# Three-layer decoder with gated recurrence, dilated attention and a hybrid mixer

A Trainium2 kernel in Tile, and a series of changes to it. Each change is traced through the code, then its result is given.

The kernel keeps 512 tokens as eight feature-major [128, 512] tiles and passes them through a gated linear recurrence, dilated attention and a convolution-recurrence hybrid, each followed by a feed-forward block, then a per-layer embedding and a final norm. Weights arrive by DMA into `raw` tiles and are split into high and low F32R halves, so that each weight product takes three matmuls, mostly through `mm3`. All PSUM tiles share tag "ps" with eight one-bank slots, and most SBUF tiles share tag "t" with 57 slots. Python generators, merged by `weave`, `chain` and `with_norm`, fix the order in which the code writes instructions for the PE, vector, scalar and GpSimd engines. Tracked tile accesses and slot releases supply the semaphores that order the engines.

## The inputs

The reference program's inputs, by name, type and shape:

~~~text
x: float32 [1, 512, 1024]
norm_mix: float32 [2, 1024]
norm_ffn: float32 [2, 1024]
hgrn_w_in: float32 [1, 1024, 4096]
hgrn_lb_logits: float32 [3, 1024]
hgrn_out_norm: float32 [1, 128]
hgrn_w_out: float32 [1, 1024, 1024]
attn_w_qkv: float32 [1, 1024, 4608]
attn_w_out: float32 [1, 1536, 1024]
ffn_w_in: float32 [2, 1024, 5632]
ffn_w_down: float32 [2, 2816, 1024]
final_norm: float32 [1024]
p_2: float32 [1, 1, 512, 256]
g_mix_2: float32 [1, 1024]
w_in_2: float32 [1, 1024, 7168]
conv4_w_2: float32 [1, 4, 1024]
conv4_b_2: float32 [1, 1024]
w_rg_r_2: float32 [1, 4, 256, 256]
b_rg_r_2: float32 [1, 4, 256]
w_rg_i_2: float32 [1, 4, 256, 256]
b_rg_i_2: float32 [1, 4, 256]
lru_lambda_2: float32 [1, 1024]
conv3_w_2: float32 [1, 3, 1024]
w_out_2: float32 [1, 1024, 1024]
g_ffn_2: float32 [1, 1024]
w_gate_up_2: float32 [1, 1024, 5632]
w_down_2: float32 [1, 2816, 1024]
g_ple_2: float32 [1, 1024]
w_ple_gate_2: float32 [1, 1024, 1024]
w_ple_2: float32 [1, 256, 1024]
g_final_2: float32 [1024]
~~~

## The kernel

This version passes the check below.

~~~python
from contextlib import ExitStack
import concourse.bass as bass
import concourse.tile as tile
from concourse import mybir
from concourse._compat import with_exitstack
F32 = mybir.dt.float32
F32R = mybir.dt.float32r
U8 = mybir.dt.uint8
AF = mybir.ActivationFunctionType
ALU = mybir.AluOpType
AX = mybir.AxisListType
P = 128
T = 512
NB = T // P
D = 1024
KD = D // P
DFF = 2816
KF = DFF // P
EPS = 1e-6
NEG = -1e30
HEADS = 8
DILS = (1, 4, 16)
ASCALE = 128 ** -0.5
_VEC = {}
_nv = 0
for _name, _n in (
    ("norm_mix", 16), ("norm_ffn", 16), ("lb", 24), ("final_norm", 8), ("g_mix", 8),
    ("conv4_w", 32), ("conv4_b", 8), ("b_r", 8), ("b_i", 8), ("lam", 8), ("conv3_w", 24),
    ("g_ffn", 8), ("g_ple", 8), ("g_final", 8), ("out_norm", 1),
):
    _VEC[_name] = (_nv, _n)
    _nv += _n
NVEC = _nv
def weave(*gens):
    live = [[g[0], g[2] if len(g) > 2 else 0.5, g[1]] for g in gens]
    while live:
        e = min(live, key=lambda e: e[1] / e[2])
        if next(e[0], live) is live:
            live.remove(e)
        e[1] += 1
def run(gen, steps=None):
    if steps is None:
        for _ in gen:
            pass
    else:
        for _ in range(steps):
            next(gen, None)
def until(gen, steps):
    for _ in range(steps):
        yield next(gen)
def chain(*gens):
    for g in gens:
        yield from g
@with_exitstack
def model(ctx: ExitStack, tc: tile.TileContext, a: dict, out: bass.AP):
    nc = tc.nc
    const = ctx.enter_context(tc.tile_pool(name="const", bufs=1))
    wp = ctx.enter_context(tc.tile_pool(name="wp", bufs=1))
    act = ctx.enter_context(tc.tile_pool(name="act", bufs=1))
    sm = ctx.enter_context(tc.tile_pool(name="sm", bufs=1))
    psp = ctx.enter_context(tc.tile_pool(name="psp", bufs=8, space=bass.MemoryType.PSUM))
    V, S, G, PE = nc.vector, nc.scalar, nc.gpsimd, nc.tensor
    def t2k(dt=F32, name="t"):
        return act.tile([P, T], dt, tag="t", name=name, bufs=57)
    def small(n, tag, bufs=2):
        return sm.tile([P, n], F32, tag=tag, name=tag, bufs=bufs)
    def psum(name="ps"):
        return psp.tile([P, T], F32, tag="ps", name=name)
    def f(x):
        return x.bitcast(F32)
    vec = const.tile([P, NVEC], F32, name="vec")
    nc.sync.dma_start(vec, a["vec"])
    h = [t2k(name="h") for _ in range(KD)]
    raw0 = [wp.tile([P, KD * P], F32, tag="raw", name="raw", bufs=3) for _ in range(2)]
    for k in range(KD):
        if k % 4 == 0:
            for i in range(2):
                c = slice(k * P, (k + 4) * P)
                nc.sync.dma_start(raw0[i][:, c], a["hgrn_fq"][0, :, i * KD * P + k * P:i * KD * P + (k + 4) * P])
                if i == 0 and k == 0:
                    nc.sync.dma_start(h[0], a["xT"][0])
        if k:
            nc.sync.dma_start(h[k], a["xT"][k])
    pin = tc.keep_in_program_order
    def par(name, i=0, n=1):
        o = _VEC[name][0] + i
        return vec[:, o:o + n]
    ident = const.tile([P, P], F32, name="ident")
    nc.sync.dma_start(ident, a["ident"])
    masks = const.tile([P, 7, 64], F32, name="masks")
    nc.sync.dma_start(masks, a["hmask"])
    ones = const.tile([P, P], F32, name="ones")
    G.memset(ones, 1.0)
    nhalf = const.tile([P, NB], F32, name="nhalf")
    G.memset(nhalf, -0.5)
    def weights(src, n, shape):
        size = shape[0] * shape[1]
        raw = wp.tile([P, n * size], F32, tag="raw", name="raw", bufs=3)
        if len(src.shape) == 3:
            nc.sync.dma_start(raw.rearrange("p (n x) -> p n x", n=n), src.rearrange("n p x -> p n x"))
        else:
            nc.sync.dma_start(raw, src)
        got = []
        for i in range(n):
            x = raw[:, i * size:(i + 1) * size]
            hi = wp.tile([P, size], F32R, tag="hi", name="whi", bufs=4)
            S.copy(hi, x)
            lo = wp.tile([P, size], F32R, tag="lo", name="wlo", bufs=4)
            V.tensor_sub(lo, x, f(hi))
            got.append([t.rearrange("p (k m) -> p k m", k=shape[0]) for t in (hi, lo)])
        return got
    def mm3(ps, wh, wl, xh, xl, start, stop):
        PE.matmul(ps, wh, xh, start=start, stop=False)
        PE.matmul(ps, wh, xl, start=False, stop=False)
        PE.matmul(ps, wl, xh, start=False, stop=stop)
    def group(items, xs, *cuts):
        n = len(xs)
        at = (0, *cuts, n)
        for lo, hi in zip(at[:-1], at[1:]):
            for ps, w in items:
                for k in range(lo, hi):
                    per = n // (len(w) // 2)
                    wh, wl = w[2 * (k // per):2 * (k // per) + 2]
                    mm3(ps, wh[:, k % per], wl[:, k % per], xs[k][0], xs[k][1], k == 0, k == n - 1)
                    yield
    def split(src, name="u"):
        hi = t2k(F32R, name + "h")
        S.copy(hi, src)
        lo = t2k(F32R, name + "l")
        V.tensor_sub(lo, src, f(hi))
        return hi, lo
    def split_scaled(src, scale, name="u", pin=lambda x: x):
        hi = t2k(F32R, name + "h")
        pin(S.activation(hi, src, AF.Copy, scale=scale))
        lo = t2k(F32R, name + "l")
        pin(V.scalar_tensor_tensor(lo, src, scale, f(hi), op0=ALU.mult, op1=ALU.subtract))
        return hi, lo
    def rstd_of(ss, n, tag, width):
        ms = small(width, tag + "m")
        V.tensor_scalar(ms, ss, 1.0 / n, EPS, op0=ALU.mult, op1=ALU.add)
        r = small(width, tag + "r")
        G.tensor_tensor(r, ms, nhalf[:, :width], op=ALU.pow)
        return r
    class Norm:
        def __init__(self, gains=None):
            self.gains, self.u, self.acc, self.pre, self.acc2 = gains, [], None, None, None
        def feed(self, k, x):
            self.part(k, x)
            self.square(x, k)
        def part(self, k, x):
            if self.gains is not None:
                self.u.append(split_scaled(x, self.gains[:, k:k + 1]))
        def add_square(self, acc, x, scale=1.0):
            sq = t2k(name="sq")
            S.activation(sq, x, AF.Square, scale=scale)
            if acc is None:
                return sq
            n = t2k(name="acc")
            V.tensor_add(n, acc, sq)
            return n
        def square(self, x, k):
            self.acc = self.add_square(self.acc, x)
            if self.pre is not None:
                self.acc2 = self.add_square(self.acc2, x, self.pre[:, k:k + 1])
        def total(self, acc):
            ps = psum("psn")
            for b in range(NB):
                PE.matmul(ps[:, b:b + 1], acc[:, b * P:(b + 1) * P], ones[:, 0:1], start=True, stop=True)
            return ps[:, 0:NB]
        def diag(self, r):
            dg = t2k(name="dg")
            for b in range(NB):
                V.tensor_scalar(dg[:, b * P:(b + 1) * P], ident, r[:, b:b + 1], None, op0=ALU.mult)
            return dg
        def mean(self):
            self.r = rstd_of(self.total(self.acc), D, "rms", NB)
            if self.pre is not None:
                v = small(NB, "rms_v")
                V.tensor_mul(v, self.total(self.acc2), self.r)
                v2 = small(NB, "rms_v2")
                V.tensor_mul(v2, v, self.r)
                r2 = rstd_of(v2, D, "rms2", NB)
                rr = small(NB, "rms_rr")
                V.tensor_mul(rr, self.r, r2)
                self.dg1, self.r = self.r, rr
            self.dg = self.diag(self.r)
        def spread(self, keep=True):
            ps = psum("psR")
            PE.matmul(ps, ones, self.dg, start=True, stop=True)
            if keep:
                self.R = t2k(name="R")
                S.copy(self.R, ps)
            else:
                self.R = ps
    def with_norm(gen, norm, wait=20, more=7):
        run(gen, wait)
        norm.mean()
        run(gen, more)
        norm.spread()
        run(gen)
    def add_to(hs, k, ps, nxt=None):
        n = t2k(name="h")
        V.tensor_add(n, hs[k], ps)
        hs[k] = n
        if nxt:
            nxt.feed(k, n)
    def scaled(ps, by, name):
        t = t2k(name=name)
        V.tensor_mul(t, ps, by)
        return t
    def hgrn(nxt):
        nm = Norm(par("norm_mix", 0, 8))
        w = [[wp.tile([P, KD * P], F32R, tag=t, name="w" + t, bufs=4) for t in ("hi", "lo")] for _ in range(2)]
        def part(i, k):
            c = slice(k * P, (k + 4) * P)
            pin(S.copy(w[i][0][:, c], raw0[i][:, c]))
            pin(V.tensor_sub(w[i][1][:, c], raw0[i][:, c], f(w[i][0][:, c])))
        for k in range(KD):
            if k % 4 == 0:
                part(0, k)
            nm.u.append(split_scaled(h[k], par("norm_mix", k), pin=pin))
            if k % 4 == 0:
                part(1, k)
        u = nm.u
        w = [[t.rearrange("p (k m) -> p k m", k=KD) for t in x] for x in w]
        ps2 = psum("psf"), psum("psq")
        run(group(list(zip(ps2, w)), u, *range(1, KD)))
        for k in range(KD):
            nm.square(h[k], k)
        lg = [par("lb", 8 * i, 8) for i in range(3)]
        mx = small(8, "lbm", 1)
        pin(V.tensor_max(mx, lg[0], lg[1]))
        mx2 = small(8, "lbm2", 1)
        V.tensor_max(mx2, mx, lg[2])
        e = small(24, "lbe", 1)
        for i in range(3):
            V.tensor_sub(e[:, 8 * i:8 * i + 8], lg[i], mx2)
        e2 = small(24, "lbe2", 1)
        S.activation(e2, e, AF.Exp)
        den = small(8, "lbd", 1)
        V.tensor_add(den, e2[:, 0:8], e2[:, 8:16])
        den2 = small(8, "lbd2", 1)
        V.tensor_add(den2, den, e2[:, 16:24])
        rec = small(8, "lbr", 1)
        V.reciprocal(rec, den2)
        lb = small(8, "lb", 1)
        V.tensor_mul(lb, e2[:, 0:8], rec)
        c2 = small(8, "c2", 1)
        V.tensor_scalar(c2, lb, -0.5, 0.5, op0=ALU.mult, op1=ALU.add)
        c1 = small(8, "c1", 1)
        V.tensor_add(c1, lb, c2)
        nc2 = small(8, "nc2", 1)
        V.tensor_scalar(nc2, c2, -1.0, None, op0=ALU.mult)
        mask4 = const.tile([P, 7, 256], U8, name="mask4")
        vals, gates, yTs = {}, {}, {}
        ys = [None] * HEADS
        def values(c):
            pss = [psum(f"psv{b}") for b in range(NB)]
            for kh in range(2):
                w = weights(a["hgrn_i"][c, kh], 2, (2, T))
                for k in range(4 * kh, 4 * kh + 4):
                    hi, lo = w[k // 2 % 2]
                    for b in range(NB):
                        uh, ul = (x[:, b * P:(b + 1) * P] for x in u[k])
                        PE.matmul(pss[b], uh, hi[:, k % 2, :], start=k == 0, stop=False)
                        PE.matmul(pss[b], uh, lo[:, k % 2, :], start=False, stop=False)
                        PE.matmul(pss[b], ul, hi[:, k % 2, :], start=False, stop=k == KD - 1)
                        yield
            for b in range(NB):
                v = t2k(name="v")
                S.activation(v, pss[b], AF.Copy, scale=nm.r[:, b:b + 1])
                vals[c, b] = v
        def right(x, m):
            return x.rearrange("p (n two m) -> p n two m", two=2, m=m)[:, :, 1, :]
        def left(x, m):
            return x.rearrange("p (n two m) -> p n two m", two=2, m=m)[:, :, 0, :]
        def front(hd, psf, psq):
            f1 = scaled(psf, nm.R, "f1")
            th = t2k(name="th")
            S.activation(th, f1, AF.Tanh, scale=0.5)
            fg = t2k(name="fg")
            V.tensor_scalar(fg, th, c2[:, hd:hd + 1], c1[:, hd:hd + 1], op0=ALU.mult, op1=ALU.add)
            kB = t2k(name="kB")
            V.tensor_scalar(kB, th, nc2[:, hd:hd + 1], c2[:, hd:hd + 1], op0=ALU.mult, op1=ALU.add)
            q1 = scaled(psq, nm.R, "q1")
            q = t2k(name="q")
            S.activation(q, q1, AF.Silu)
            return q, kB, fg
        heads = {}
        def head_qf(hd, done=True):
            w = weights(a["hgrn_fq"][hd], 2, (KD, P))
            psf = psum("psf")
            yield from group([(psf, w[0])], u)
            psq = psum("psq")
            yield from group([(psq, w[1])], u)
            heads[hd] = front(hd, psf, psq) if done else (psf, psq)
        def grow(A, kB, tot, m):
            n = T // (2 * m)
            tv = tot.rearrange("p (n two) -> p n two", two=2)
            V.tensor_mul(right(A, m), right(A, m), tv[:, :, 0:1].to_broadcast([P, n, m]))
            V.tensor_mul(left(kB, m), left(kB, m), tv[:, :, 1:2].to_broadcast([P, n, m]))
        def head_scores(hd):
            q, kB, fg = heads.pop(hd)
            ps = psum("psd")
            for b in range(NB):
                c = slice(b * P, (b + 1) * P)
                PE.matmul(ps[:, c], kB[:, c], q[:, c], start=True, stop=True)
            sc = t2k(name="sc")
            V.tensor_mul(sc.rearrange("p (b t) -> p b t", b=NB), ps.rearrange("p (b t) -> p b t", b=NB),
                         ident.unsqueeze(1).to_broadcast([P, NB, P]))
            A = t2k(name="A")
            V.tensor_mul(A, q, fg)
            yield
            tot = fg
            m = 1
            for lv in range(7):
                ps = psum("psl")
                for b in range(NB):
                    c = slice(b * P, (b + 1) * P)
                    PE.matmul(ps[:, b * 64:(b + 1) * 64].rearrange("p (n m) -> p n m", m=m), kB[:, c],
                              right(A[:, c], m), start=True, stop=True)
                grow(A, kB, tot, m)
                nt = sm.tile([P, T // (2 * m)], F32, tag=f"tot{lv}", name=f"tot{lv}", bufs=2)
                V.tensor_mul(nt, tot[:, 0::2], tot[:, 1::2])
                tot = nt
                V.copy_predicated(right(sc, m), mask4[:, lv].rearrange("p (n m) -> p n m", m=m),
                                  ps[:, 0:256].rearrange("p (n m) -> p n m", m=m))
                m *= 2
                yield
            psa = psum("psa")
            for i, (s, t) in enumerate(((0, 1), (2, 3))):
                PE.matmul(psa[:, i * P:(i + 1) * P], kB[:, s * P:(s + 1) * P], A[:, t * P:(t + 1) * P],
                          start=True, stop=True)
            grow(A, kB, tot, m)
            sa = act.tile([P, 2 * P], F32, tag="sa", name="sa", bufs=2)
            S.copy(sa, psa[:, 0:2 * P])
            yield
            psb = psum("psb")
            for s in range(2):
                PE.matmul(psb[:, s * 256:(s + 1) * 256], kB[:, s * P:(s + 1) * P], A[:, 256:512],
                          start=True, stop=True)
            sb = t2k(name="sb")
            S.copy(sb, psb)
            heads[hd] = sc, sa, sb
            yield
        def head_out(hd):
            sc, sa, sb = heads.pop(hd)
            c, o = divmod(hd, 4)
            vv = [vals[c, b][:, o * P:(o + 1) * P] for b in range(NB)]
            ps = psum("pso")
            def parts(t):
                got = [(sc[:, t * P:(t + 1) * P], t)]
                if t in (1, 3):
                    got.append((sa[:, (t // 2) * P:(t // 2 + 1) * P], t - 1))
                if t >= 2:
                    for s in range(2):
                        got.append((sb[:, s * 256 + (t - 2) * P:s * 256 + (t - 1) * P], s))
                return got
            ss = small(NB, "oss")
            sq = t2k(name="osq")
            for t in range(NB):
                got = parts(t)
                for i, (w, s) in enumerate(got):
                    PE.matmul(ps[:, t * P:(t + 1) * P], w, vv[s], start=i == 0, stop=i == len(got) - 1)
                yield
            for t in range(NB):
                S.activation(sq[:, t * P:(t + 1) * P], ps[:, t * P:(t + 1) * P], AF.Square, accum_out=ss[:, t:t + 1])
            rs = rstd_of(ss, P, "on", NB)
            y = t2k(name="y")
            V.tensor_mul(y.rearrange("p (b v) -> p b v", b=NB), ps.rearrange("p (b v) -> p b v", b=NB),
                         rs.unsqueeze(2).to_broadcast([P, NB, P]))
            yield
            yield
            pt = psum("pst")
            for b in range(NB):
                PE.transpose(pt[:, b * P:(b + 1) * P], y[:, b * P:(b + 1) * P], ident)
            yT = t2k(name="yT")
            S.activation(yT, pt, AF.Copy, scale=par("out_norm"))
            yTs[hd] = yT
            merge(hd)
            yield
        def gate(hd):
            w = weights(a["hgrn_g"][hd], 1, (KD, P))
            ps = psum("psg")
            yield from group([(ps, w[0])], u)
            g1 = scaled(ps, nm.R, "g1")
            gs = t2k(name="gs")
            S.activation(gs, g1, AF.Silu)
            gates[hd] = gs
            merge(hd)
        def merge(hd):
            if hd in yTs and hd in gates:
                z = t2k(name="z")
                V.tensor_mul(z, yTs.pop(hd), gates.pop(hd))
                ys[hd] = split(z, "y")
        qf2 = head_qf(2)
        with_norm(chain(head_qf(1, False), until(qf2, 14)), nm, 16, 6)
        heads[0] = front(0, *ps2)
        heads[1] = front(1, *heads[1])
        pin(V.tensor_copy(mask4.rearrange("p l (b x) -> p l b x", b=NB), masks.unsqueeze(2).to_broadcast([P, 7, NB, 64])))
        weave((head_scores(0), 11), (head_scores(1), 11, 1.0),
              (chain(qf2, values(0), head_qf(3), values(1)), 82))
        weave((head_scores(2), 11), (head_scores(3), 11, 1.0), (chain(head_out(0), head_out(1)), 14),
              (chain(head_qf(4), head_qf(5), gate(0), gate(1)), 48))
        weave((head_scores(4), 11), (head_scores(5), 11, 1.0), (chain(head_out(2), head_out(3)), 14),
              (chain(head_qf(6), head_qf(7), gate(2), gate(3)), 48))
        weave((head_scores(6), 11), (head_scores(7), 11, 1.0), (chain(head_out(4), head_out(5)), 14),
              (chain(*[gate(i) for i in range(4, 8)]), 32))
        last = chain(head_out(6), head_out(7))
        items = []
        for mp in range(2):
            w = weights(a["hgrn_out"][mp], 2, (KD, P))
            items += [(psum("psm"), w[i]) for i in range(2)]
        class Ys:
            def __len__(self):
                return KD
            def __getitem__(self, k):
                return ys[k]
        weave((group(items, Ys(), KD - 2), 32), (last, 19))
        for m in range(4):
            add_to(h, m, items[m][0], nxt)
        for mp in range(2, 4):
            w = weights(a["hgrn_out"][mp], 2, (KD, P))
            for i in range(2):
                ps = psum("psm")
                run(group([(ps, w[i])], ys))
                add_to(h, 2 * mp + i, ps, nxt)
    def ffn(hs, nm, w_in, w_down, nxt, between=None):
        u = nm.u
        hid = []
        def hidden(psg, psu):
            g1 = scaled(psg, nm.R, "g1")
            gs = t2k(name="gs")
            S.activation(gs, g1, AF.Silu)
            u1 = scaled(psu, nm.R, "u1")
            z = t2k(name="hid")
            V.tensor_mul(z, u1, gs)
            hid.append(z)
        items = []
        for j in range(2):
            w = weights(a[w_in][j], 2, (KD, P))
            items += [(psum("psgu"), w[i]) for i in range(2)]
        with_norm(group(items, u, 4), nm)
        for j in range(2):
            hidden(items[2 * j][0], items[2 * j + 1][0])
        first = {}
        for j in range(2, KF):
            w = weights(a[w_in][j], 2, (KD, P))
            psg, psu = psum("psg"), psum("psu")
            run(group([(psg, w[0])], u))
            run(group([(psu, w[1])], u))
            if j == KF - 1:
                for k in range(2):
                    first[k] = split(hid[k], "hd")
            hidden(psg, psu)
        due = []
        for mh in range(2):
            pss = [psum(f"psd{i}") for i in range(4)]
            w = {}
            for k in range(KF):
                if k % 4 == 0:
                    n = min(2, (KF - k) // 2)
                    got = weights(a[w_down][mh, k // 2:k // 2 + n], n, (2, T))
                    for i in range(n):
                        w[k // 2 + i] = got[i]
                hi, lo = w[k // 2]
                xh, xl = first.pop(k, None) or split(hid[k], "hd")
                for m in range(4):
                    c = slice(m * P, (m + 1) * P)
                    mm3(pss[m], hi[:, k % 2, c], lo[:, k % 2, c], xh, xl, k == 0, k == KF - 1)
                if due and k % 3 == 2:
                    add_to(hs, *due.pop(0), nxt)
            due += [(4 * mh + m, pss[m]) for m in range(4)]
            if mh == 0:
                for k in range(2):
                    first[k] = split(hid[k], "hd")
                if between:
                    between()
        for m, ps in due:
            add_to(hs, m, ps)
        for m, _ in due:
            nxt.part(m, hs[m])
        for m, _ in due:
            nxt.square(hs[m], m)
    def attention(nm, nxt):
        ropes = const.tile([P, 2, T], F32, name="ropes")
        pin(nc.sync.dma_start(ropes, a["rope"]))
        amask = const.tile([P, 3, P], F32, name="amask")
        pin(nc.sync.dma_start(amask, a["amask"]))
        maskr = const.tile([P, 3, P], F32R, name="maskr")
        pin(S.copy(maskr, amask))
        identr = const.tile([P, P], F32R, name="identr")
        pin(S.copy(identr, ident))
        u = nm.u
        def order(x, dil):
            return x.rearrange("p (j r) -> p r j", r=dil)
        def roped(ps, dil, name):
            t1 = t2k(name="t1")
            V.tensor_mul(t1, ps, cs[0])
            t2 = t2k(name="t2")
            V.tensor_mul(t2[0:64], ps[64:128], cs[1][64:128])
            V.tensor_mul(t2[64:128], ps[0:64], cs[1][0:64])
            o = t2k(name=name)
            V.tensor_add(o.rearrange("p (r j) -> p r j", r=dil), order(t1, dil), order(t2, dil))
            return o
        cs, qk, pr, st = [], {}, {}, {}
        def pair(j):
            w = weights(a["attn_qk"][j], 2, (KD, P))
            return [(psum("psqk"), w[i]) for i in range(2)]
        def rope_pair(j, items):
            qk[j] = roped(items[0][0], DILS[j // 4], "Q"), roped(items[1][0], DILS[j // 4], "K")
        def pairs(g):
            for j in range(4 * g, 4 * g + 4):
                items = pair(j)
                yield from group(items, u)
                rope_pair(j, items)
        def by_head(x):
            return x.rearrange("p (h s) -> p h s", h=4)
        def scores(g):
            for b in range(NB):
                st[g, b] = sm.tile([P, 2, 4], F32, tag=f"st{g}{b}", name=f"st{g}{b}")
                units = [(b, 0 if g < 2 else 2)] + ([(b - 1, 1)] if g == 0 and b else [])
                pss = []
                for s, mk in units:
                    ps = psum("pss")
                    PE.matmul(by_head(ps), identr, maskr[:, mk].unsqueeze(1).to_broadcast([P, 4, P]),
                              start=True, stop=False)
                    for i in range(4):
                        q, k = qk[4 * g + i]
                        PE.matmul(ps[:, i * P:(i + 1) * P], q[:, b * P:(b + 1) * P], k[:, s * P:(s + 1) * P],
                                  start=False, stop=i == 3)
                    pss.append(ps)
                    yield
                m, l = st[g, b][:, 0, :], st[g, b][:, 1, :]
                V.reduce_max(m, by_head(pss[0]), axis=AX.X)
                if len(units) > 1:
                    m2 = small(4, "mx2")
                    V.reduce_max(m2, by_head(pss[1]), axis=AX.X)
                    V.tensor_max(m, m, m2)
                nb = small(4, "nb")
                V.tensor_scalar(nb, m, -ASCALE, None, op0=ALU.mult)
                ls = [l] + [small(4, "l2") for _ in units[1:]]
                for (s, _), ps, ll in zip(units, pss, ls):
                    p = t2k(name="prob")
                    for i in range(4):
                        S.activation(p[:, i * P:(i + 1) * P], ps[:, i * P:(i + 1) * P], AF.Exp, scale=ASCALE,
                                     bias=nb[:, i:i + 1], accum_out=ll[:, i:i + 1])
                    pr.setdefault((g, b), []).append((s, p))
                if len(units) > 1:
                    V.tensor_add(l, l, ls[1])
        ctok = {}
        def stats():
            nat = {}
            for w in range(2):
                for g, dil in enumerate(DILS):
                    ps = psum("psst")
                    for b in range(NB):
                        PE.transpose(ps[0:4, b * P:(b + 1) * P], st[g, b][:, w, :], ident)
                    nat[w, g] = t2k(name="nat")[0:4]
                    S.copy(nat[w, g].rearrange("p (j r) -> p j r", r=dil), ps[0:4].rearrange("p (r j) -> p j r", r=dil))
                    yield
            top = t2k(name="top")[0:4]
            V.tensor_max(top, nat[0, 0], nat[0, 1])
            V.tensor_max(top, top, nat[0, 2])
            den = t2k(name="den")[0:4]
            for g in range(3):
                V.tensor_sub(nat[0, g], nat[0, g], top)
                S.activation(nat[0, g], nat[0, g], AF.Exp, scale=ASCALE)
                V.tensor_mul(nat[1, g], nat[1, g], nat[0, g])
            V.tensor_add(den, nat[1, 0], nat[1, 1])
            V.tensor_add(den, den, nat[1, 2])
            for _ in range(12):
                yield
            ps = psum("psc")
            for w in range(2):
                for g, dil in enumerate(DILS):
                    x = nat[0, g] if w == 0 else den
                    if dil > NB:
                        y = t2k(name="nato")[0:4]
                        S.copy(y.rearrange("p (r j) -> p r j", r=dil), order(x, dil))
                        x, dil = y, 1
                    x = order(x, dil)
                    for b in range(NB):
                        c = 4 * (12 * w + NB * g + b)
                        xx = x[:, b, :] if dil == NB else x[:, 0, b * P:(b + 1) * P]
                        PE.transpose(ps[:, c:c + 4], xx, ident[0:4, 0:4])
                    yield
            rec = small(48, "rec", 1)
            V.reciprocal(rec, ps[:, 48:96])
            ct = small(48, "ctok", 1)
            V.tensor_mul(ct, ps[:, 0:48], rec)
            ctok[0] = ct
        vt = {}
        def values():
            for hp in range(6):
                w = weights(a["attn_v"][hp], 2, (KD, P))
                for i in range(2):
                    hd = 2 * hp + i
                    dil = DILS[hd // 4]
                    ps = psum("psv")
                    yield from group([(ps, w[i])], u)
                    vf = t2k(name="vf")
                    V.tensor_mul(vf.rearrange("p (r j) -> p r j", r=dil), order(ps, dil), order(nm.R, dil))
                    late.append((hd, vf))
                    if len(late) > 1:
                        turn()
            turn()
        late = []
        def turn():
            hd, vf = late.pop(0)
            pt = psum("psvt")
            for b in range(NB):
                PE.transpose(pt[:, b * P:(b + 1) * P], vf[:, b * P:(b + 1) * P], ident)
            v = t2k(name="vt")
            S.copy(v, pt)
            vt[hd] = v
        os = [None] * 12
        def outs(g):
            dil = DILS[g]
            pts = {}
            for b in range(NB):
                for s, p in pr.pop((g, b)):
                    x = t2k(name="pn")
                    c = ctok[0][:, (g * NB + b) * 4:(g * NB + b) * 4 + 4]
                    V.tensor_mul(by_head(x), by_head(p), c.unsqueeze(2).to_broadcast([P, 4, P]))
                    pt = psum("pspt")
                    for i in range(4):
                        PE.transpose(pt[:, i * P:(i + 1) * P], x[:, i * P:(i + 1) * P], ident)
                    y = t2k(name="pT")
                    S.copy(y, pt)
                    pts.setdefault(b, []).append((s, y))
                    yield
            for i in range(4):
                ps = psum("pso")
                v = vt.pop(4 * g + i)
                for b in range(NB):
                    for n, (s, y) in enumerate(pts[b]):
                        PE.matmul(ps[:, b * P:(b + 1) * P], v[:, s * P:(s + 1) * P],
                                  y[:, i * P:(i + 1) * P], start=n == 0, stop=n == len(pts[b]) - 1)
                src = ps.rearrange("p (r j) -> p j r", r=dil)
                oh = t2k(F32R, "oh")
                S.copy(oh.rearrange("p (j r) -> p j r", r=dil), src)
                ol = t2k(F32R, "ol")
                V.tensor_sub(ol.rearrange("p (j r) -> p j r", r=dil), src, f(oh).rearrange("p (j r) -> p j r", r=dil))
                os[4 * g + i] = oh, ol
                yield
        items = pair(0) + pair(1)
        with_norm(group(items, u, 4), nm)
        for i in range(2):
            cs.append(t2k(name="cs"))
            V.tensor_mul(cs[i], ropes[:, i, :], nm.R)
        for j in range(2):
            rope_pair(j, items[2 * j:2 * j + 2])
        for j in range(2, 4):
            items = pair(j)
            run(group(items, u))
            rope_pair(j, items)
        weave((pairs(1), 64), (scores(0), 7))
        weave((pairs(2), 64), (scores(1), 4))
        vg = values()
        sg = chain(scores(2), stats(), outs(0), outs(1))
        run(vg, 3)
        weave((vg, 93), (sg, 4 + 24 + 11 + 8))
        class Os:
            def __len__(self):
                return 12
            def __getitem__(self, k):
                return os[k]
        items = []
        for m in range(2):
            w = weights(a["attn_out"][m], 2, (6, P))
            items.append((psum("psm"), w[0] + w[1]))
        weave((group(items, Os(), 8), 24), (outs(2), 10))
        for m in range(2):
            add_to(h, m, items[m][0], nxt)
        for m in range(2, KD):
            w = weights(a["attn_out"][m], 2, (6, P))
            ps = psum("psm")
            run(group([(ps, w[0] + w[1])], os))
            add_to(h, m, ps, nxt)
    def hybrid_norm():
        gg = small(8, "gg", 1)
        V.tensor_mul(gg, par("final_norm", 0, 8), par("g_mix", 0, 8))
        n = Norm(gg)
        n.pre = par("final_norm", 0, 8)
        return n
    def hybrid(n1, nxt):
        lam = par("lam", 0, 8)
        ab = small(8, "sp_a", 1)
        pin(V.tensor_scalar(ab, lam, -1.0, None, op0=ALU.mult))
        V.tensor_tensor(ab, ab, lam, op=ALU.min)
        z = small(8, "sp_z", 1)
        pin(S.activation(z, ab, AF.Exp))
        d = small(8, "sp_d", 1)
        V.tensor_scalar(d, z, 2.0, None, op0=ALU.add)
        V.reciprocal(d, d)
        w = small(8, "sp_w", 1)
        V.tensor_mul(w, z, d)
        w2 = small(8, "sp_w2", 1)
        V.tensor_mul(w2, w, w)
        s = small(8, "sp_s", 1)
        G.memset(s, 2.0 / 17)
        for n in (15, 13, 11, 9, 7, 5, 3, 1):
            V.tensor_mul(s, s, w2)
            V.tensor_scalar(s, s, 2.0 / n, None, op0=ALU.add)
        V.tensor_mul(s, s, w)
        neg = small(8, "sp_n", 1)
        V.tensor_scalar(neg, lam, -1.0, 0.0, op0=ALU.mult, op1=ALU.max)
        sp2 = small(8, "sp2", 1)
        V.tensor_add(sp2, s, neg)
        V.tensor_scalar(sp2, sp2, 2.0, None, op0=ALU.mult)
        sp4 = small(8, "sp4", 1)
        V.tensor_scalar(sp4, sp2, -2.0, None, op0=ALU.mult)
        hb = small(16, "hb", 1)
        V.tensor_scalar(hb[:, 0:8], par("b_r", 0, 8), 0.5, None, op0=ALU.mult)
        V.tensor_scalar(hb[:, 8:16], par("b_i", 0, 8), 0.5, None, op0=ALU.mult)
        u = n1.u
        fac = {}
        def stream(name, c):
            w = weights(a["w2_" + name][c], 2, (KD, P))
            return [(psum("ps_" + name), w[i]) for i in range(2)]
        def go(name, c):
            items = stream(name, c)
            run(group(items, u))
            return [ps for ps, _ in items]
        xc, us, hs = {}, {}, {}
        def padded(name):
            xp = act.tile([P, T + 4], F32, tag="xp", name=name, bufs=2)
            G.memset(xp[:, 0:4], 0.0)
            return xp
        def rnn_in(c, pss):
            for i in range(2):
                j = 2 * c + i
                xp = padded("xp")
                V.tensor_mul(xp[:, 4:T + 4], pss[i], fac["R"])
                y = t2k(name="xc")
                V.tensor_scalar(y, xp[:, 4:T + 4], par("conv4_w", 24 + j), par("conv4_b", j),
                                op0=ALU.mult, op1=ALU.add)
                for k in range(3):
                    V.scalar_tensor_tensor(y, xp[:, 1 + k:T + 1 + k], par("conv4_w", 8 * k + j), y,
                                           op0=ALU.mult, op1=ALU.add)
                xc[j] = y
                us[j] = split(y, "xc")
        def gates(c):
            w = weights(a["w2_rg"][c], 2, (2, 2 * P))
            tg = []
            for which in range(2):
                hi, lo = w[which]
                for i in range(2):
                    ps = psum("ps_rg")
                    for k in range(2):
                        cc = slice(i * P, (i + 1) * P)
                        mm3(ps, hi[:, k, cc], lo[:, k, cc], us[2 * c + k][0], us[2 * c + k][1], k == 0, k == 1)
                    t = t2k(name="tg")
                    j = 2 * c + i
                    S.activation(t, ps, AF.Tanh, scale=0.5, bias=hb[:, 8 * which + j:8 * which + j + 1])
                    tg.append(t)
            tps, das = [], []
            for i in range(2):
                j = 2 * c + i
                tp = t2k(name="tp")
                S.activation(tp, tg[i], AF.Tanh, scale=sp2[:, j:j + 1], bias=sp2[:, j:j + 1])
                tps.append(tp)
                da = t2k(name="da")
                S.activation(da, tg[i], AF.Exp, scale=sp4[:, j:j + 1], bias=sp4[:, j:j + 1])
                das.append(da)
            for i in range(2):
                S.activation(tps[i], tps[i], AF.Sqrt, scale=0.25)
            for i in range(2):
                j = 2 * c + i
                gx = t2k(name="gx")
                V.scalar_tensor_tensor(gx, tg[2 + i], 1.0, xc.pop(j), op0=ALU.add, op1=ALU.mult)
                V.scalar_tensor_tensor(tps[i], das[i], 1.0, tps[i], op0=ALU.add, op1=ALU.mult)
                V.tensor_mul(gx, gx, tps[i])
                hs[j] = t2k(name="hs")
                V.tensor_tensor_scan(hs[j], das[i], gx, 0.0, op0=ALU.mult, op1=ALU.add)
                us.pop(j)
        def conv_in(pc, px, c):
            got = []
            for i in range(2):
                j = 2 * c + i
                c1 = scaled(pc[i], fac["RS"], "c1")
                xp = padded("cx")
                V.tensor_mul(xp[:, 4:T + 4], px[i], c1)
                y = t2k(name="cv")
                V.tensor_scalar(y, xp[:, 4:T + 4], par("conv3_w", 16 + j), None, op0=ALU.mult)
                for k in range(2):
                    V.scalar_tensor_tensor(y, xp[:, 2 + k:T + 2 + k], par("conv3_w", 8 * k + j), y,
                                           op0=ALU.mult, op1=ALU.add)
                V.tensor_mul(y, y, fac["R"])
                got.append(y)
            return got
        ms = [None] * 8
        x2 = []
        rx0, cc0 = stream("rnn_x", 0), stream("conv_c", 0)
        g = chain(group(rx0 + cc0, u, 4))
        run(g, 20)
        n1.mean()
        run(g, 9)
        n1.spread()
        run(g)
        fac["R"] = n1.R
        R = n1.R
        fac["RS"] = t2k(name="RS")
        V.tensor_mul(fac["RS"], fac["R"], fac["R"])
        rx1, cx0 = stream("rnn_x", 1), stream("conv_x", 0)
        g = group(rx1 + cx0, u)
        n1.dg = n1.diag(n1.dg1)
        run(g, 16)
        n1.spread()
        R1 = n1.R
        run(g)
        rnn_in(0, [ps for ps, _ in rx0])
        pc = [ps for ps, _ in cc0]
        px = [ps for ps, _ in cx0]
        rnn_in(1, [ps for ps, _ in rx1])
        for c in range(4):
            cv = conv_in(pc, px, c)
            pb = go("conv_b", c)
            for i in range(2):
                V.tensor_mul(cv[i], pb[i], cv[i])
            gates(c)
            pg = go("gate_conv", c)
            for i in range(2):
                g1 = scaled(pg[i], fac["R"], "g1")
                S.activation(g1, g1, AF.Tanh, scale=0.5)
                V.scalar_tensor_tensor(cv[i], g1, 1.0, cv[i], op0=ALU.add, op1=ALU.mult)
            if c < 2:
                rnn_in(c + 2, go("rnn_x", c + 2))
            py = go("rnn_y", c)
            yr = []
            for i in range(2):
                y1 = scaled(py[i], fac["R"], "y1")
                S.activation(y1, y1, AF.Gelu_apprx_tanh)
                V.tensor_mul(y1, y1, hs.pop(2 * c + i))
                yr.append(y1)
            pr = go("gate_rnn", c)
            for i in range(2):
                g1 = scaled(pr[i], fac["R"], "g2")
                S.activation(g1, g1, AF.Tanh, scale=0.5)
                V.scalar_tensor_tensor(yr[i], g1, 1.0, yr[i], op0=ALU.add, op1=ALU.mult)
                m = t2k(name="mg")
                V.tensor_add(m, yr[i], cv[i])
                V.tensor_scalar(m, m, 0.5, None, op0=ALU.mult)
                ms[2 * c + i] = split(m, "mg")
            if c == 1:
                for k in range(KD):
                    n = t2k(name="x2")
                    V.scalar_tensor_tensor(n, h[k], par("final_norm", k), R1, op0=ALU.mult, op1=ALU.mult)
                    x2.append(n)
            if c < 3:
                pc = go("conv_c", c + 1)
                px = go("conv_x", c + 1)
        items = []
        for mp in range(2):
            w = weights(a["w2_out"][mp], 2, (KD, P))
            items += [(psum("psm"), w[i]) for i in range(2)]
        run(group(items, ms, 6))
        for m in range(4):
            add_to(x2, m, items[m][0], nxt)
        for mp in range(2, 4):
            w = weights(a["w2_out"][mp], 2, (KD, P))
            for i in range(2):
                ps = psum("psm")
                run(group([(ps, w[i])], ms))
                add_to(x2, 2 * mp + i, ps, nxt)
        return x2
    pt = []
    def ple_in():
        for k in range(2):
            p = t2k(name="p")
            pin(nc.sync.dma_start(p, a["pT"][k]))
            pt.append(split(p, "p"))
    def ple(x, nm, nxt):
        wpl = []
        for half in range(2):
            wh, wl = weights(a["w_ple"][half], 1, (2, T))[0]
            for m in range(4):
                ps = psum("pspl")
                for k in range(2):
                    c = slice(m * P, (m + 1) * P)
                    mm3(ps, wh[:, k, c], wl[:, k, c], pt[k][0], pt[k][1], k == 0, k == 1)
                e = t2k(name="pe")
                S.activation(e, ps, AF.Copy, scale=0.5)
                wpl.append(e)
        def merge(m, ps):
            g1 = scaled(ps, nm.R, "g1")
            S.activation(g1, g1, AF.Tanh, scale=0.5)
            e = t2k(name="ge")
            V.scalar_tensor_tensor(e, g1, 1.0, wpl[m], op0=ALU.add, op1=ALU.mult)
            n = t2k(name="h")
            V.tensor_add(n, x[m], e)
            x[m] = n
            nxt.feed(m, n)
        items = []
        for mp in range(2):
            w = weights(a["w_ple_gate"][mp], 2, (KD, P))
            items += [(psum("psgt"), w[i]) for i in range(2)]
        with_norm(group(items, nm.u, 4), nm, 10, 6)
        for m in range(4):
            merge(m, items[m][0])
        for mp in range(2, 4):
            w = weights(a["w_ple_gate"][mp], 2, (KD, P))
            for i in range(2):
                ps = psum("psgt")
                run(group([(ps, w[i])], nm.u))
                merge(2 * mp + i, ps)
    n_ffn0 = Norm(par("norm_ffn", 0, 8))
    hgrn(n_ffn0)
    n_att = Norm(par("norm_mix", 8, 8))
    ffn(h, n_ffn0, "ffn_in0", "ffn_down0", n_att)
    n_ffn1 = Norm(par("norm_ffn", 8, 8))
    attention(n_att, n_ffn1)
    n_hyb = hybrid_norm()
    ffn(h, n_ffn1, "ffn_in1", "ffn_down1", n_hyb)
    n_ffn2 = Norm(par("g_ffn", 0, 8))
    x = hybrid(n_hyb, n_ffn2)
    n_ple = Norm(par("g_ple", 0, 8))
    ffn(x, n_ffn2, "gate_up2", "down2", n_ple, ple_in)
    n_fin = Norm()
    ple(x, n_ple, n_fin)
    n_fin.mean()
    n_fin.spread(keep=False)
    for k in range(KD):
        o = t2k(name="o")
        V.scalar_tensor_tensor(o, x[k], par("g_final", k), n_fin.R, op0=ALU.mult, op1=ALU.mult)
        (nc.sync if k % 2 else nc.scalar).dma_start(out[k], o)
def _cols(w, mc=P, n=2):
    k, m = w.shape
    return w.reshape(k // P, P, m // (n * mc), n, mc).transpose(2, 1, 3, 0, 4).reshape(m // (n * mc), P, -1)
def _rows(w, mc, kt):
    k, n = w.shape
    return w.reshape(k // (P * kt), kt, P, n // mc, mc).transpose(3, 0, 2, 1, 4).reshape(n // mc, k // (P * kt), P, -1)
def _pairs(w1, w2):
    import numpy as np
    k, n = w1.shape
    w = np.stack([w1.reshape(k, n // P, P), w2.reshape(k, n // P, P)], axis=2).reshape(k, 2 * n)
    return _cols(w)
def _vec(v):
    v = v.reshape(-1, P)
    return v.T
def _constants():
    import numpy as np
    ident = np.eye(P, dtype=np.float32)
    s, t = np.arange(P)[:, None], np.arange(P)[None, :]
    hmask = np.zeros((P, 7, 64), np.float32)
    for lv in range(7):
        m = 1 << lv
        rt = np.array([x for x in range(P) if (x // m) % 2])[None, :]
        hmask[:, lv] = ((s // (2 * m) == rt // (2 * m)) & ((s // m) % 2 == 0)).astype(np.float32)
    q, k = s, t
    am = np.stack([k <= q, k >= q, (k // 32 == q // 32) & (k <= q)], axis=1)
    amask = np.where(am, np.float32(0), np.float32(NEG)).astype(np.float32)
    inv = (1.0 / (np.float32(10000.0) ** (np.arange(0, P, 2, dtype=np.float32) / np.float32(P)))).astype(np.float32)
    ang = inv[:, None] * np.arange(T, dtype=np.float32)[None, :]
    c, sn = np.cos(ang).astype(np.float32), np.sin(ang).astype(np.float32)
    rope = np.stack([np.concatenate([c, c]), np.concatenate([sn, -sn])], axis=1)
    return {"ident": ident, "hmask": hmask, "amask": amask, "rope": rope}
def _arrays(i):
    import numpy as np
    g = {}
    g["xT"] = i["x"][0].T.reshape(KD, P, T)
    g["pT"] = i["p_2"][0, 0].T.reshape(2, P, T)
    w = i["hgrn_w_in"][0]
    q, fg, v, gt = (w[:, n * D:(n + 1) * D] for n in range(4))
    g["hgrn_fq"] = _pairs(fg, q)
    g["hgrn_i"] = _rows(v, T, 4)
    g["hgrn_g"] = _cols(gt, n=1)
    g["hgrn_out"] = _cols(i["hgrn_w_out"][0])
    w = i["attn_w_qkv"][0]
    n = w.shape[1] // 3
    g["attn_qk"] = _pairs(w[:, :n], w[:, n:2 * n])
    g["attn_v"] = _cols(w[:, 2 * n:])
    g["attn_out"] = _cols(i["attn_w_out"][0], n=1)
    for l in range(2):
        g[f"ffn_in{l}"] = _pairs(i["ffn_w_in"][l][:, :DFF], i["ffn_w_in"][l][:, DFF:])
        g[f"ffn_down{l}"] = _rows(i["ffn_w_down"][l], T, 2)
    w = i["w_in_2"][0]
    for n, name in enumerate(("rnn_x", "rnn_y", "conv_b", "conv_c", "conv_x", "gate_rnn", "gate_conv")):
        g["w2_" + name] = _cols(w[:, n * D:(n + 1) * D])
    rg = np.concatenate([i["w_rg_r_2"][0], i["w_rg_i_2"][0]], axis=2)
    g["w2_rg"] = np.stack([_cols(x, 2 * P)[0] for x in rg])
    g["w2_out"] = _cols(i["w_out_2"][0])
    g["gate_up2"] = _pairs(i["w_gate_up_2"][0][:, :DFF], i["w_gate_up_2"][0][:, DFF:])
    g["down2"] = _rows(i["w_down_2"][0], T, 2)
    g["w_ple_gate"] = _cols(i["w_ple_gate_2"][0])
    g["w_ple"] = _rows(i["w_ple_2"][0], T, 2)[:, 0]
    src = {
        "norm_mix": i["norm_mix"], "norm_ffn": i["norm_ffn"], "lb": i["hgrn_lb_logits"],
        "final_norm": i["final_norm"], "g_mix": i["g_mix_2"], "conv4_w": i["conv4_w_2"], "conv4_b": i["conv4_b_2"],
        "b_r": i["b_rg_r_2"], "b_i": i["b_rg_i_2"], "lam": i["lru_lambda_2"], "conv3_w": i["conv3_w_2"],
        "g_ffn": i["g_ffn_2"], "g_ple": i["g_ple_2"], "g_final": i["g_final_2"], "out_norm": i["hgrn_out_norm"],
    }
    g["vec"] = np.concatenate([_vec(src[n]) for n in _VEC], axis=1)
    g.update(_constants())
    return {n: np.ascontiguousarray(x) for n, x in g.items()}
def kernel(**inputs):
    import numpy as np
    import concourse.bacc as bacc
    from concourse.bass_utils import run_bass_kernel_spmd
    nc = bacc.Bacc("TRN2", target_bir_lowering=False, num_devices=1)
    host = _arrays({n: np.asarray(x) for n, x in inputs.items()})
    arrays, args = {}, {}
    for n, x in host.items():
        arrays[f"in_{n}"] = x
        args[n] = nc.dram_tensor(f"in_{n}", x.shape, mybir.dt.from_np(x.dtype), kind="ExternalInput").ap()
    out = nc.dram_tensor("out_0", (KD, P, T), F32, kind="ExternalOutput").ap()
    with tile.TileContext(nc) as tc:
        model(tc, args, out)
    r = run_bass_kernel_spmd(nc, [arrays], core_ids=[0])
    got = r.results[0]["out_0"]
    return np.ascontiguousarray(got.reshape(D, T).T)[None]
~~~

## The check

Each version is built for the chip and then run in the instruction-level simulator with its race detector on. The run must end, and the outputs must be finite and agree with the reference within bounds. A version can fail by a data race (a PSUM bank conflict among them), a semaphore race, a deadlock, NaN or inf, wrong values, a read of memory that it has not written, or a refusal by the build. The simulator fills memory that was never written with NaN and refuses most reads of bytes that still belong to an earlier tile. Tile gives a tile its slot at its first write; tiles of one tag take their slots in the order in which the code first writes them, while other ready work may be reordered; a deadlock over slots is found when the kernel is built.

## Change 1, to the kernel above

~~~diff
--- before.py
+++ after.py
@@ -165,8 +165,8 @@
         def total(self, acc):
             ps = psum("psn")
             for b in range(NB):
-                PE.matmul(ps[:, b:b + 1], acc[:, b * P:(b + 1) * P], ones[:, 0:1], start=True, stop=True)
-            return ps[:, 0:NB]
+                PE.matmul(ps[:, b * P:(b + 1) * P], acc[:, b * P:(b + 1) * P], ones, start=True, stop=True)
+            return ps[:, 0::P]
         def diag(self, r):
             dg = t2k(name="dg")
             for b in range(NB):
@@ -324,7 +324,7 @@
                 V.tensor_mul(nt, tot[:, 0::2], tot[:, 1::2])
                 tot = nt
                 V.copy_predicated(right(sc, m), mask4[:, lv].rearrange("p (n m) -> p n m", m=m),
-                                  ps[:, 0:256].rearrange("p (n m) -> p n m", m=m))
+                                  right(ps, m))
                 m *= 2
                 yield
             psa = psum("psa")
~~~

The change makes `total` multiply each block by all of `ones` and return `ps[:, 0::P]`, and makes the `copy_predicated` of `head_scores` take `right(ps, m)`. Two things are to be checked: whether `ps[:, 0::P]` gives one column of sums per token block, and whether `right(ps, m)` names the columns that the `psl` matmuls write, in the order of `mask4`.

In `total`, block `b` of `acc` is the stationary operand, so each matmul against `ones` yields 128 equal columns of feature sums, one row per token. `ps[:, 0::P]` takes columns 0, 128, 256 and 384, one for each block. The PSUM page of the Trainium skill says that a starting matmul clears bits and not data, so the four results stand together. This place holds.

In `head_scores` the four matmuls of a level write `ps[:, b * 64:(b + 1) * 64]`, which is columns 0 to 255, packed. `right(ps, m)` spans all 512 columns and takes every second run of `m`. That is 256 columns, and 128 of them lie at 256 or above; at level 0 they are 257, 259 and so on to 511. The `psl` matmuls write none of these, so their bytes still belong to an earlier "ps" tile, such as a full-width `psf`, and the simulator refuses the read.

The lower columns are also misordered: at level 0, element 0 reads column 1, while its score lies in column 0. The refusal comes before any output is compared.

Verdict: it reads memory that it has not written, or goes out of bounds.

Result: the version read memory that it had not written, or went out of bounds.

~~~text
RuntimeError: Attempt to read data for psum tensor psl_485 (id: 15) accessed memory that's potentially conflicting with
  - psf_335 (line 68, id: 6)
~~~

## Change 2, to the kernel above

~~~diff
--- before.py
+++ after.py
@@ -32,9 +32,9 @@
     _nv += _n
 NVEC = _nv
 def weave(*gens):
-    live = [[g[0], g[2] if len(g) > 2 else 0.5, g[1]] for g in gens]
+    live = [[g, 0, n] for g, n in gens]
     while live:
-        e = min(live, key=lambda e: e[1] / e[2])
+        e = min(live, key=lambda e: (e[1] + 0.5) / e[2])
         if next(e[0], live) is live:
             live.remove(e)
         e[1] += 1
@@ -393,18 +393,18 @@
                 z = t2k(name="z")
                 V.tensor_mul(z, yTs.pop(hd), gates.pop(hd))
                 ys[hd] = split(z, "y")
-        qf2 = head_qf(2)
-        with_norm(chain(head_qf(1, False), until(qf2, 14)), nm, 16, 6)
+        va = values(0)
+        with_norm(chain(head_qf(1, False), until(va, 10)), nm, 16, 6)
         heads[0] = front(0, *ps2)
         heads[1] = front(1, *heads[1])
         pin(V.tensor_copy(mask4.rearrange("p l (b x) -> p l b x", b=NB), masks.unsqueeze(2).to_broadcast([P, 7, NB, 64])))
-        weave((head_scores(0), 11), (head_scores(1), 11, 1.0),
-              (chain(qf2, values(0), head_qf(3), values(1)), 82))
-        weave((head_scores(2), 11), (head_scores(3), 11, 1.0), (chain(head_out(0), head_out(1)), 14),
+        weave((head_scores(0), 11), (head_scores(1), 11),
+              (chain(va, head_qf(2), head_qf(3), values(1)), 86))
+        weave((head_scores(2), 11), (head_scores(3), 11), (chain(head_out(0), head_out(1)), 14),
               (chain(head_qf(4), head_qf(5), gate(0), gate(1)), 48))
-        weave((head_scores(4), 11), (head_scores(5), 11, 1.0), (chain(head_out(2), head_out(3)), 14),
+        weave((head_scores(4), 11), (head_scores(5), 11), (chain(head_out(2), head_out(3)), 14),
               (chain(head_qf(6), head_qf(7), gate(2), gate(3)), 48))
-        weave((head_scores(6), 11), (head_scores(7), 11, 1.0), (chain(head_out(4), head_out(5)), 14),
+        weave((head_scores(6), 11), (head_scores(7), 11), (chain(head_out(4), head_out(5)), 14),
               (chain(*[gate(i) for i in range(4, 8)]), 32))
         last = chain(head_out(6), head_out(7))
         items = []
@@ -800,16 +800,10 @@
         n1.spread()
         run(g)
         fac["R"] = n1.R
-        R = n1.R
         fac["RS"] = t2k(name="RS")
         V.tensor_mul(fac["RS"], fac["R"], fac["R"])
         rx1, cx0 = stream("rnn_x", 1), stream("conv_x", 0)
-        g = group(rx1 + cx0, u)
-        n1.dg = n1.diag(n1.dg1)
-        run(g, 16)
-        n1.spread()
-        R1 = n1.R
-        run(g)
+        run(group(rx1 + cx0, u))
         rnn_in(0, [ps for ps, _ in rx0])
         pc = [ps for ps, _ in cc0]
         px = [ps for ps, _ in cx0]
@@ -844,9 +838,12 @@
                 V.tensor_scalar(m, m, 0.5, None, op0=ALU.mult)
                 ms[2 * c + i] = split(m, "mg")
             if c == 1:
+                dg = n1.diag(n1.dg1)
+                ps = psum("psR1")
+                PE.matmul(ps, ones, dg, start=True, stop=True)
                 for k in range(KD):
                     n = t2k(name="x2")
-                    V.scalar_tensor_tensor(n, h[k], par("final_norm", k), R1, op0=ALU.mult, op1=ALU.mult)
+                    V.scalar_tensor_tensor(n, h[k], par("final_norm", k), ps, op0=ALU.mult, op1=ALU.mult)
                     x2.append(n)
             if c < 3:
                 pc = go("conv_c", c + 1)
~~~

The change gives `weave` equal starting offsets, starts `values(0)` inside `with_norm` in place of `head_qf(2)`, and forms the `x2` scale in a `psR1` tile at `c == 1`. Two things are to be checked: whether `psR` can get one of the eight `psp` slots before any work that needs `nm.R`, and whether `n1.dg1` keeps its values until `n1.diag` reads it.

`with_norm` takes 16 steps of `head_qf(1, False)`, calls `norm.mean()`, takes 6 steps of `values(0)`, then calls `norm.spread()`. In code order the "ps" tiles are `psf` and `psq` of head 0, `psf` and `psq` of head 1, `psn`, `psv0` to `psv3`, then `psR`. `psn` is released once `rstd_of` has read it, so 4 + 4 tiles fill the eight slots and `psR` waits.

The four `psf` and `psq` tiles are read by `scaled(psf, nm.R, "f1")` and `scaled(psq, nm.R, "q1")`. They need `nm.R`, which `S.copy(self.R, ps)` makes from `psR`. The four `psv` tiles are read by `S.activation(v, pss[b], AF.Copy, ...)`. `v` shares tag "t" with `R`, first writes of a tag keep code order, and `R` comes first, so even finished sums stay in place. All eight holders wait for `psR`, and `psR` waits for one of them.

`n1.dg1` is the "rmsr" tile of `n1.mean()`. The next tile of that tag comes from `n_ffn2`, after `hybrid`, so that place holds. The circle over slots already stops the build.

Verdict: it deadlocks.

Result: the version deadlocked.

~~~text
DeadlockException: Deadlock detected!
Tile xp_10273 (needed by I-10274, InstMemset from kernel.py::729) is waiting for a slot of tag 'xp' (without tag= or offset=, a tile's tag is its name) of pool 'act' (bufs=2); all of that tag's slots are held by xp_10249, xp_10261.
Tile psR_357 (needed by I-358, InstMatmult from kernel.py::189) is waiting for a slot of tag 'ps' of pool 'psp' (bufs=8); all of that tag's slots are held by psf_146, psf_261, psq_147, psq_286, psv0_325, psv1_326, psv2_327, psv3_328.
Tile whi_770 (needed by I-771, InstTensorCopy from kernel.py::107) is waiting for a slot of tag 'hi' of pool 'wp' (bufs=4); all of that tag's slots are held by whi_542, whi_546, whi_654, whi_658.
[cut]
~~~

## Change 3, to the kernel above

~~~diff
--- before.py
+++ after.py
@@ -165,8 +165,8 @@
         def total(self, acc):
             ps = psum("psn")
             for b in range(NB):
-                PE.matmul(ps[:, b:b + 1], acc[:, b * P:(b + 1) * P], ones[:, 0:1], start=True, stop=True)
-            return ps[:, 0:NB]
+                PE.matmul(ps[:, b * P:(b + 1) * P], acc[:, b * P:(b + 1) * P], ones, start=True, stop=True)
+            return ps[:, 0::P]
         def diag(self, r):
             dg = t2k(name="dg")
             for b in range(NB):
@@ -317,8 +317,7 @@
                 ps = psum("psl")
                 for b in range(NB):
                     c = slice(b * P, (b + 1) * P)
-                    PE.matmul(ps[:, b * 64:(b + 1) * 64].rearrange("p (n m) -> p n m", m=m), kB[:, c],
-                              right(A[:, c], m), start=True, stop=True)
+                    PE.matmul(ps[:, c], kB[:, c], A[:, c], start=True, stop=True)
                 grow(A, kB, tot, m)
                 nt = sm.tile([P, T // (2 * m)], F32, tag=f"tot{lv}", name=f"tot{lv}", bufs=2)
                 V.tensor_mul(nt, tot[:, 0::2], tot[:, 1::2])
@@ -327,41 +326,39 @@
                                   ps[:, 0:256].rearrange("p (n m) -> p n m", m=m))
                 m *= 2
                 yield
-            psa = psum("psa")
-            for i, (s, t) in enumerate(((0, 1), (2, 3))):
-                PE.matmul(psa[:, i * P:(i + 1) * P], kB[:, s * P:(s + 1) * P], A[:, t * P:(t + 1) * P],
+            c, o = divmod(hd, 4)
+            pk = psum("pskt")
+            for b in range(NB - 1):
+                PE.transpose(pk[:, b * P:(b + 1) * P], kB[:, b * P:(b + 1) * P], ident)
+            kT = t2k(name="kT")
+            S.copy(kT[:, :3 * P], pk[:, :3 * P])
+            yield
+            pst = psum("pstate")
+            for b in range(NB - 1):
+                PE.matmul(pst[:, b * P:(b + 1) * P], kT[:, b * P:(b + 1) * P], vals[c, b][:, o * P:(o + 1) * P],
                           start=True, stop=True)
-            grow(A, kB, tot, m)
-            sa = act.tile([P, 2 * P], F32, tag="sa", name="sa", bufs=2)
-            S.copy(sa, psa[:, 0:2 * P])
-            yield
-            psb = psum("psb")
-            for s in range(2):
-                PE.matmul(psb[:, s * 256:(s + 1) * 256], kB[:, s * P:(s + 1) * P], A[:, 256:512],
-                          start=True, stop=True)
-            sb = t2k(name="sb")
-            S.copy(sb, psb)
-            heads[hd] = sc, sa, sb
+            st = t2k(name="state")
+            S.copy(st[:, 0:P], pst[:, 0:P])
+            for b in range(1, NB - 1):
+                V.scalar_tensor_tensor(st[:, b * P:(b + 1) * P], st[:, (b - 1) * P:b * P], tot[:, b:b + 1],
+                                       pst[:, b * P:(b + 1) * P], op0=ALU.mult, op1=ALU.add)
+            heads[hd] = sc, A, st
             yield
         def head_out(hd):
-            sc, sa, sb = heads.pop(hd)
+            sc, A, st = heads.pop(hd)
             c, o = divmod(hd, 4)
-            vv = [vals[c, b][:, o * P:(o + 1) * P] for b in range(NB)]
             ps = psum("pso")
             def parts(t):
-                got = [(sc[:, t * P:(t + 1) * P], t)]
-                if t in (1, 3):
-                    got.append((sa[:, (t // 2) * P:(t // 2 + 1) * P], t - 1))
-                if t >= 2:
-                    for s in range(2):
-                        got.append((sb[:, s * 256 + (t - 2) * P:s * 256 + (t - 1) * P], s))
+                got = [(sc[:, t * P:(t + 1) * P], vals[c, t][:, o * P:(o + 1) * P])]
+                if t:
+                    got.append((A[:, t * P:(t + 1) * P], st[:, (t - 1) * P:t * P]))
                 return got
             ss = small(NB, "oss")
             sq = t2k(name="osq")
             for t in range(NB):
                 got = parts(t)
-                for i, (w, s) in enumerate(got):
-                    PE.matmul(ps[:, t * P:(t + 1) * P], w, vv[s], start=i == 0, stop=i == len(got) - 1)
+                for i, (w, x) in enumerate(got):
+                    PE.matmul(ps[:, t * P:(t + 1) * P], w, x, start=i == 0, stop=i == len(got) - 1)
                 yield
             for t in range(NB):
                 S.activation(sq[:, t * P:(t + 1) * P], ps[:, t * P:(t + 1) * P], AF.Square, accum_out=ss[:, t:t + 1])
@@ -902,9 +899,38 @@
         for mp in range(2, 4):
             w = weights(a["w_ple_gate"][mp], 2, (KD, P))
             for i in range(2):
+                m = 2 * mp + i
                 ps = psum("psgt")
                 run(group([(ps, w[i])], nm.u))
-                merge(2 * mp + i, ps)
+                if m < KD - 1:
+                    merge(m, ps)
+        m = KD - 1
+        g1, e, n, sq, acc = (t2k(name=x) for x in ("g1", "ge", "h", "sq", "acc"))
+        H = T // 2
+        for i in range(2):
+            c = slice(i * H, (i + 1) * H)
+            V.tensor_mul(g1[:, c], ps[:, c], nm.R[:, c])
+            S.activation(g1[:, c], g1[:, c], AF.Tanh, scale=0.5)
+            V.scalar_tensor_tensor(e[:, c], g1[:, c], 1.0, wpl[m][:, c], op0=ALU.add, op1=ALU.mult)
+            V.tensor_add(n[:, c], x[m][:, c], e[:, c])
+            S.activation(sq[:, c], n[:, c], AF.Square)
+            V.tensor_add(acc[:, c], nxt.acc[:, c], sq[:, c])
+        x[m] = n
+        for i in range(2):
+            pn, pR = psum("psn"), psum("psR")
+            for b in range(2):
+                bb = 2 * i + b
+                PE.matmul(pn[:, b * P:(b + 1) * P], acc[:, bb * P:(bb + 1) * P], ones, start=True, stop=True)
+            r = rstd_of(pn[:, 0:H:P], D, "rmsh", 2)
+            dg = t2k(name="dg")
+            for b in range(2):
+                V.tensor_scalar(dg[:, b * P:(b + 1) * P], ident, r[:, b:b + 1], None, op0=ALU.mult)
+            PE.matmul(pR[:, 0:H], ones, dg[:, 0:H], start=True, stop=True)
+            for k in range(KD):
+                o = t2k(name="o")
+                V.scalar_tensor_tensor(o[:, 0:H], x[k][:, i * H:(i + 1) * H], par("g_final", k), pR[:, 0:H],
+                                       op0=ALU.mult, op1=ALU.mult)
+                (nc.sync if k % 2 else nc.scalar).dma_start(out[k][:, i * H:(i + 1) * H], o[:, 0:H])
     n_ffn0 = Norm(par("norm_ffn", 0, 8))
     hgrn(n_ffn0)
     n_att = Norm(par("norm_mix", 8, 8))
@@ -919,12 +945,6 @@
     ffn(x, n_ffn2, "gate_up2", "down2", n_ple, ple_in)
     n_fin = Norm()
     ple(x, n_ple, n_fin)
-    n_fin.mean()
-    n_fin.spread(keep=False)
-    for k in range(KD):
-        o = t2k(name="o")
-        V.scalar_tensor_tensor(o, x[k], par("g_final", k), n_fin.R, op0=ALU.mult, op1=ALU.mult)
-        (nc.sync if k % 2 else nc.scalar).dma_start(out[k], o)
 def _cols(w, mc=P, n=2):
     k, m = w.shape
     return w.reshape(k // P, P, m // (n * mc), n, mc).transpose(2, 1, 3, 0, 4).reshape(m // (n * mc), P, -1)
~~~

The change widens the matmuls of `total` and of the `head_scores` levels, replaces `sa` and `sb` by a running state `st`, and moves the final normalisation into `ple` by halves. Two things are to be checked: whether `ps[:, 0:256]` in `copy_predicated` holds the scores that `mask4` selects, and whether `A`, `kT`, `tot` and `st` carry the right decay between blocks.

Each level now writes `ps[:, c]` as `kB[:, c]` against all 128 columns of `A[:, c]`, so the score of token t lies in column t of 512. `copy_predicated` still reads `ps[:, 0:256]` as 64 packed right-half columns per block, in the order of `mask4`, and writes them to `right(sc, m)`. At level 0, element 0 targets `sc` column 1 but reads column 0, the product with `A` of token 0. Element 128 targets column 257, in block 2, but reads column 128, a score of block 1. Columns 256 to 511 are never read. Every column that is read was written, so nothing is refused and `sc` fills with wrong scores.

After seven levels `A` holds `q` times the decay from its block's start, `kB` the decay to its block's end, and `tot` four block totals. `pst` sums `kT` times the values, and `st` for block `b` is the previous state times `tot[:, b:b + 1]` plus `pst`. `A` against `st` of block `t - 1` is then the right carry, so this place holds.

`head_out` adds that carry to `sc` times the values, so every head's output is wrong.

Verdict: it gives wrong values.

Result: the version gave wrong values.

~~~text
output 0 (1, 512, 1024): relative error 6.583e-01 (under 2e-2 is asked for); farthest at (0, 290, 263): 1.5089757442474365 for -2.4167768955230713
~~~
